# A change to a kernel

A Trainium2 kernel in Tile. Each change is traced through the code before it is run; then its result is given, and at the end why.

## The inputs

From the reference program:

~~~python
D_MODEL = 1024
BATCH = 1
SEQ = 512
DEPTH = 2
N_MIXERS = 2
D_PLE = 256
D_FF = 2816
RMS_EPS = 1e-6
SSD_EXPAND = 2
SSD_D_INNER = SSD_EXPAND * D_MODEL
SSD_HEAD_DIM = 64
SSD_HEADS = SSD_D_INNER // SSD_HEAD_DIM
SSD_GROUPS = 8
SSD_D_STATE = 128
SSD_CONV = 5
SSD_CHUNK = 128
SSD_BC = SSD_GROUPS * SSD_D_STATE
SSD_CONV_DIM = SSD_D_INNER + 4 * SSD_BC
SSD_IN_DIM = SSD_D_INNER + SSD_CONV_DIM + 2 * SSD_HEADS
GRID_W = 64
NA_HEAD_DIM = 64
NA_HEADS = D_MODEL // NA_HEAD_DIM
NA_WIN_ROWS = 8
NA_WIN_COLS = 16
NA_QBLOCK_COLS = 16
NA_KBLOCK_COLS = NA_QBLOCK_COLS + NA_WIN_COLS
NA_RPB_ROWS = 2 * NA_WIN_ROWS - 1
NA_RPB_COLS = 2 * NA_WIN_COLS - 1
N_SSD_LAYERS = (DEPTH + 1) // 2
N_NA_LAYERS = DEPTH // 2
kernel_name = "bidir_hybrid_ssd_natten_macaron"
~~~

The reference program's inputs, by name, type and shape:

~~~text
x: float32 [1, 512, 1024]
p: float32 [2, 1, 512, 256]
ffn1_norm: float32 [2, 1024]
ffn1_w_gu: float32 [2, 1024, 5632]
ffn1_w_down: float32 [2, 2816, 1024]
mix_norm: float32 [2, 1024]
ffn2_norm: float32 [2, 1024]
ffn2_w_gu: float32 [2, 1024, 5632]
ffn2_w_down: float32 [2, 2816, 1024]
ple_norm: float32 [2, 1024]
ple_w_gate: float32 [2, 1024, 1024]
ple_w_proj: float32 [2, 256, 1024]
ple_post_norm: float32 [2, 1024]
ssd_w_in: float32 [1, 1024, 8256]
ssd_conv_w: float32 [1, 5, 6144]
ssd_conv_b: float32 [1, 6144]
ssd_dt_bias: float32 [1, 2, 32]
ssd_a_log: float32 [1, 2, 32]
ssd_d: float32 [1, 32]
ssd_norm: float32 [1, 2048]
ssd_w_out: float32 [1, 2048, 1024]
na_w_qkv: float32 [1, 1024, 3072]
na_q_norm: float32 [1, 64]
na_k_norm: float32 [1, 64]
na_rpb: float32 [1, 16, 15, 31]
na_w_out: float32 [1, 1024, 1024]
~~~

## The kernel

This version passes the check below. Parts that the changes do not touch are left out, as marked.

~~~python
from contextlib import ExitStack
import concourse.bass as bass
import concourse.tile as tile
from concourse import mybir
from concourse._compat import with_exitstack
F32 = mybir.dt.float32
F32R = mybir.dt.float32r
I32 = mybir.dt.int32
AF = mybir.ActivationFunctionType
ALU = mybir.AluOpType
AX = mybir.AxisListType
P = 128
T = 512
D = 1024
KD = D // P
DEPTH = 2
FF = 2816
NF = FF // P
FIRST = ((0, 6), (6, 10), (10, 14), (14, 18), (18, 22))
OTHERS = ((0, 4), (4, 8), (8, 12), (12, 16), (16, 22))
HT = T // 2
EPS = 1e-6
NH = 32
NG = 8
NC = T // P
NEG = -1.0e30
SCRATCH = 1024
FILL = 12288 - 10016
C_G1, C_GM, C_G2, C_GP, C_GQ = 0, 16, 32, 48, 64
C_SN = 80
C_D = 96
C_CW = 112
C_CB = 352
C_DTB, C_NQ, C_NK = 400, 401, 402
C_N = 403
M_LE, M_GE, M_GT, M_LT, M_ID, M_BLK, M_SEL = 0, 128, 256, 384, 512, 640, 768
M_N = 896
KC0 = (0, 8, 24, 32)
VAR = (0, 1, 1, 2)
TURN = (0, 3, 1, 5, 2, 4, 6)
# ... lines 41 to 57 left out
def trunk(ctx, tc, A, out):
    nc = tc.nc
    v, s, g, te, sy = nc.vector, nc.scalar, nc.gpsimd, nc.tensor, nc.sync
    cp = ctx.enter_context(tc.tile_pool(name="cp", bufs=1))
    sp = ctx.enter_context(tc.tile_pool(name="sp", bufs=12))
    fp = ctx.enter_context(tc.tile_pool(name="fp", bufs=1))
    v.memset(fp.tile([P, FILL // 4], F32, name="fill")[:, :1], 0.0)
    wp = ctx.enter_context(tc.tile_pool(name="wp", bufs=4))
    bp = ctx.enter_context(tc.tile_pool(name="bp", bufs=1))
    ps = ctx.enter_context(tc.tile_pool(name="ps", bufs=2, space=bass.MemoryType.PSUM))
    dp = ctx.enter_context(tc.tile_pool(name="dp", bufs=1, space=bass.MemoryType.DRAM))
    uid = [0]
    def nm(t):
        uid[0] += 1
        return f"{t}{uid[0]}"
    def sm(shape, dt=F32):
        return sp.tile([P] + list(shape), dt, name=nm("sm"), tag="sm", bufs=12)
    def slot(tag, bufs):
        return lambda dt=F32: bp.tile([P, T], dt, name=nm(tag), tag=tag, bufs=bufs)
    hs, t2, sc, sq = slot("hs", 8), slot("t2", 7), slot("sc", 15), slot("sq", 4)
    def md(dt=F32):
        return bp.tile([P, 2, T], dt, name=nm("md"), tag="md", bufs=24)
    def xa(dt=F32R):
        return md(dt)
    def rt(dt=F32):
        return bp.tile([P, T], dt, name=nm("rt"), tag="rt", bufs=3)
    def bank(tag, bufs):
        return ps.tile([P, T], F32, name=nm("ps"), tag=tag, bufs=bufs)
    mm_bank = lambda: bank("mm", 5)
    px_bank = lambda: bank("px", 3)
    cst = cp.tile([P, C_N], F32, name="cst")
    h = [hs() for _ in range(KD)]
    msk = cp.tile([P, M_N], F32, name="msk")
    ones_d = cp.tile([P, P], F32, name="ones_d")
    v.memset(ones_d, 1.0 / D)
    mean = {}
    for scale in (1.0, 4.0, 0.5):
        mean[scale] = cp.tile([P, P], F32R, name=f"mean{len(mean)}")
        s.mul(out=mean[scale], in_=ones_d, mul=scale)
    idle = ps.tile([P, T], F32, name="idle", tag="px", bufs=3)
    for _ in range(14):
        te.matmul(out=idle[:, :P], lhsT=ones_d, rhs=ones_d, start=True, stop=True)
    warm = cp.tile([P, 1], F32, name="warm")
    ident = msk[:, M_ID:M_ID + P]
    def col(i):
        return cst[:, i:i + 1]
    def park(k):
        hd = dp.tile([P, T], F32, name=nm("hd"))
        sy.dma_start(out=hd, in_=h[k])
        h[k] = None
        return hd
    def fetch(k, hd):
        h[k] = hs()
        sy.dma_start(out=h[k], in_=hd)
# ... lines 112 to 119 left out
                def ahead(p, i_):
                    if i_ == 0:
                        yield "g", [gw[p - plain // 2, x, y] for x, y in ((1, 0), (0, 0), (1, 1), (0, 1))]
                    yield "s", (p, i_)
# ... lines 124 to 161 left out
    def load_unit():
        src, tag = loads.pop(0)
        raw = wp.tile([P, 1024], F32, name=nm("wr"), tag="wr", bufs=4) if tag == "wr" else wide()
        n = src.shape[-1]
        sy.dma_start(out=raw[:, :n], in_=src)
        raws.append((raw, n, tag))
        waiting[tag] += 1
    def take():
        if not raws:
            load_unit()
        raw, n, tag = raws.pop(0)
        waiting[tag] -= 1
        return raw, n
    def top_up():
        while loads and waiting[loads[0][1]] < {"wr": 3, "md": 2}[loads[0][1]]:
            load_unit()
    def split_raw(raw, n):
        hi = wp.tile([P, 1024], F32R, name=nm("wh"), tag="wh", bufs=3)
        splits.append(s.copy(out=hi[:, :n], in_=raw[:, :n]))
        lo = wp.tile([P, 1024], F32R, name=nm("wl"), tag="wl", bufs=3)
        v.tensor_sub(out=lo[:, :n], in0=raw[:, :n], in1=hi[:, :n])
        ready.append((hi, lo))
    def wide():
        return md().rearrange("p a b -> p (a b)")
# ... lines 186 to 213 left out
    def unit(last=False):
        while (not last or not ready) and len(ready) < 3 and prep_next():
            pass
        return ready.pop(0)
    def ahead(norm):
        with tc.issue_after(norm.ss.last.ins):
            for _ in range(4):
                prep_next()
    def part(xp, x, cols):
        return xp[x][:, cols] if isinstance(xp, tuple) else xp[:, x, cols]
    def gemm(pt, w, pairs, first=True, last=True, off=0, cols=slice(0, T), behind=False):
        hi, lo = w
        n = len(pairs)
        for k, xp in enumerate(pairs):
            sl = slice((off + k) * P, (off + k + 1) * P)
            m = te.matmul(out=pt, lhsT=hi[:, sl], rhs=part(xp, 0, cols), start=first and k == 0, stop=False)
            if behind and k == 0:
                tc.keep_in_program_order(m)
            te.matmul(out=pt, lhsT=hi[:, sl], rhs=part(xp, 1, cols), start=False, stop=False)
            gemm.last = te.matmul(out=pt, lhsT=lo[:, sl], rhs=part(xp, 0, cols), start=False,
                                  stop=last and k == n - 1)
# ... lines 235 to 252 left out
    def split(dst, src, gain):
        if gain is None:
            cast = s.copy(out=dst[:, 0, :], in_=src)
            split.low = v.tensor_sub(out=dst[:, 1, :], in0=src, in1=dst[:, 0, :])
        else:
            cast = s.activation(out=dst[:, 0, :], in_=src, func=AF.Copy, scale=gain)
            split.low = v.scalar_tensor_tensor(out=dst[:, 1, :], in0=src, scalar=gain, in1=dst[:, 0, :],
                                               op0=ALU.mult, op1=ALU.subtract)
        return cast
    def newton_rsqrt(m, y, a):
        v.tensor_scalar(out=y.bitcast(I32), in0=m.bitcast(I32), scalar1=1, scalar2=None, op0=ALU.arith_shift_right)
        v.tensor_scalar(out=y.bitcast(I32), in0=y.bitcast(I32), scalar1=-1, scalar2=0x5F3759DF,
                        op0=ALU.mult, op1=ALU.add)
        for _ in range(3):
            v.tensor_mul(out=a, in0=y, in1=y)
            v.scalar_tensor_tensor(out=a, in0=a, scalar=-0.5, in1=m, op0=ALU.mult, op1=ALU.mult)
            last = v.scalar_tensor_tensor(out=y, in0=a, scalar=1.5, in1=y, op0=ALU.add, op1=ALU.mult)
        return last
    def seeded_rsqrt(m, y, a):
        s.activation(out=y, in_=m, func=AF.Ln)
        s.activation(out=y, in_=y, func=AF.Exp, scale=-0.5)
        s.activation(out=a, in_=y, func=AF.Square)
        v.scalar_tensor_tensor(out=a, in0=a, scalar=-0.5, in1=m, op0=ALU.mult, op1=ALU.mult)
        v.scalar_tensor_tensor(out=y, in0=a, scalar=1.5, in1=y, op0=ALU.add, op1=ALU.mult)
    class SumSq:
        def __init__(self):
            self.acc = None
        def add(self, src, fast=False):
            q = sq()
            s.activation(out=q, in_=src, func=AF.Square)
            if self.acc is None:
                self.acc = q
            else:
                (v if fast else g).tensor_add(out=self.acc, in0=self.acc, in1=q)
        def begin(self, scale=1.0, eps=EPS, behind=None):
            self.scale, self.hi, self.lo = scale, sq(F32R), rt(F32R)
            cast = s.copy(out=self.hi, in_=self.acc)
            with tc.issue_after((behind or cast).ins):
                s.preload_act_table_set("natural_log_exp_and_others")
            self.last = v.scalar_tensor_tensor(out=self.lo, in0=self.acc, scalar=eps * D / (scale * P), in1=self.hi,
                                               op0=ALU.add, op1=ALU.subtract)
        def spread(self, follows=None):
# ... lines 295 to 301 left out
            if follows is not None:
                with tc.issue_after(square.ins):
                    s.preload_act_table(follows)
            v.scalar_tensor_tensor(out=a, in0=a, scalar=-0.5, in1=pt, op0=ALU.mult, op1=ALU.mult)
            v.scalar_tensor_tensor(out=y, in0=a, scalar=1.5, in1=y, op0=ALU.add, op1=ALU.mult)
            self.y = y
        def end(self):
            return self.y
    class Norm:
        def __init__(self, gain, alloc=xa):
            self.gain = gain
            self.alloc = alloc
            self.ss = SumSq()
            self.pairs = []
        def prep(self, k, count=True):
            pr = self.alloc()
            self.last_cast = split(pr, h[k], col(self.gain + k))
            self.pairs.append(pr)
            if count:
                self.count(k)
        def count(self, k, fast=False):
            self.ss.add(h[k], fast=fast or k == KD - 1)
        def begin(self, half=False):
            if half:
                self.ss.begin(4.0, 4.0 * EPS)
            else:
                self.ss.begin()
        def spread(self, follows):
            self.ss.spread(follows)
        def end(self):
            return self.ss.end()
    def ffn(norm, nxt, between=None, first=None, at=4):
        R = [None]
        mids = {}
        held = []
        def mid():
            norm.begin()
            ahead(norm)
# ... lines 340 to 373 left out
        def activate(f, pg, pu):
            gm = t2()
            v.tensor_mul(out=gm, in0=pg, in1=R[0])
            s.activation(out=gm, in_=gm, func=AF.Silu)
            um = t2()
            v.tensor_mul(out=um, in0=pu, in1=R[0])
            v.tensor_mul(out=um, in0=um, in1=gm)
            m = md(F32R)
            split(m, um, None)
            mids[f] = m
        xs = [[None] * 4 for _ in range(7)]
        spare = []
        def sc_r():
            return bp.tile([P, T], F32R, name=nm("sc"), tag="sc", bufs=15)
# ... lines 388 to 407 left out
            def room():
                if kk < 3:
                    return sc_r(), sc_r()
                m = md(F32R)
                return m[:, 0, :], m[:, 1, :]
# ... lines 413 to 447 left out
            def whole(to, more=False):
                for j in range(2):
                    o = to[:, j * HT:(j + 1) * HT]
                    if more:
                        v.tensor_add(out=o, in0=pt[j][:, HT:], in1=o)
                    else:
                        s.copy(out=o, in_=pt[j][:, HT:])
                    v.tensor_add(out=o, in0=pt[j][:, :HT], in1=o)
# ... lines 456 to 478 left out
        def halve(hl, x, c):
            x = x.rearrange("p (j t) -> p j t", j=2)
            s.copy(out=hl[0][:, :, c], in_=x)
            v.tensor_sub(out=hl[1][:, :, c], in0=x, in1=hl[0][:, :, c])
# ... lines 483 to 538 left out
        def finish():
            r3 = ss.end()
            for n in range(KD):
                pp[n] = (pp[n], r3)
        yield pp, (lambda: ss.begin(4.0, 4.0 * EPS)), ss.spread, finish
    def ple(l, norm, pp, nxt):
        halves = (slice(0, T // 2), slice(T // 2, T))
        def gate(n, pt, R, cs):
            if isinstance(pp[n], tuple):
                p_, r3 = pp[n]
                tc.keep_in_program_order(
                    v.scalar_tensor_tensor(out=p_, in0=p_, scalar=col(C_GQ + 8 * l + n), in1=r3, op0=ALU.mult,
                                           op1=ALU.mult))
                pp[n] = p_
            u = t2()[:, cs]
            v.tensor_mul(out=u, in0=pt, in1=R[:, cs])
            s.activation(out=u, in_=u, func=AF.Tanh)
            v.scalar_tensor_tensor(out=u, in0=u, scalar=1.0, in1=pp[n][:, cs], op0=ALU.add, op1=ALU.mult)
            v.tensor_add(out=h[n][:, cs], in0=h[n][:, cs], in1=u)
        R = None
        for n in range(KD):
# ... lines 560 to 578 left out
            if n == 1:
                R = norm.end()
# ... lines 581 to 585 left out
    def ssd(norm, nxt):
        ccw = cp.tile([P, 288], F32, name="ccw")
        v.tensor_scalar(out=ccw, in0=cst[:, C_CW:C_CW + 288], scalar1=0.5, scalar2=None, op0=ALU.mult)
        ea = cp.tile([P, 64], F32, name="ea")
        sy.dma_start(out=ea, in_=A["alog"].to_broadcast([P, 64]))
        ones_t = cp.tile([P, P], F32, name="ones_t")
# ... lines 592 to 601 left out
        R = norm.end()
# ... lines 603 to 607 left out
        cdec = cp.tile([P, 3, 2, 32], F32, name="cdec")
        crow = dp.tile([2, NH, T], F32, name="crow")
        vrow = dp.tile([2, NH, T], F32, name="vrow")
# ... lines 611 to 665 left out
            def lines(to, x):
                for c in range(NC):
                    sy.dma_start(out=to[:, :, cs(c)].rearrange("d h t -> h d t"),
                                 in_=rowt[c * 32:(c + 1) * 32, x:x + 256].rearrange("h (d t) -> h d t", d=2))
# ... lines 670 to 673 left out
        ydram = dp.tile([16, P, T], F32, name="ydram")
        ss = SumSq()
        def conv(src, ct, dst):
            a = t2()
            w = lambda j: ccw[:, j * 48 + ct:j * 48 + ct + 1]
            conv.tap = s.activation(out=a, in_=src, func=AF.Identity, scale=w(2), bias=ccw[:, 240 + ct:241 + ct])
            for j in (0, 1, 3, 4):
                o = j - 2
# ... lines 682 to 684 left out
            th = t2()
            with tc.issue_after(steps.log.ins):
                conv.tanh = s.activation(out=th, in_=a, func=AF.Tanh)
            v.scalar_tensor_tensor(out=dst, in0=th, scalar=1.0, in1=a, op0=ALU.add, op1=ALU.mult)
        def project(gi):
            bt, ct_, xt, zt = md(), md(), md(), md()
            cts = (16 + gi, 32 + gi, 24 + gi, 40 + gi, 2 * gi, 2 * gi + 1)
            dsts = (bt[:, 0], bt[:, 1], ct_[:, 0], ct_[:, 1], xt[:, 0], xt[:, 1])
            due = []
            for i in range(8):
                raw = gi == 0 and i < 3
                if gi == 0 and i == 0:
                    pt = pt0
                else:
                    pt, w = mm_bank(), unit()
                    c = 6 if gi == 0 and i == 6 else KD
                    gemm(pt, w, (norm.pairs if raw else xn)[:c], last=c == KD)
                    if c < KD:
                        with tc.issue_after(gemm.last.ins):
                            next(sizes)
                        gemm(pt, w, xn[c:], first=False, off=c)
                if gi > 1 and i == 0:
                    yield
                if i < 6:
                    if raw:
                        xb = t2()
                        v.tensor_mul(out=xb, in0=pt, in1=R)
                        pt = xb
                    due.append((pt, cts[i], dsts[i]))
                while len(due) > (2 if gi == 0 and i < 5 else 0):
                    conv(*due.pop(0))
                if i > 5:
                    th = t2()
                    s.activation(out=th, in_=pt, func=AF.Tanh, scale=0.5)
                    v.scalar_tensor_tensor(out=zt[:, i - 6, :], in0=th, scalar=1.0, in1=pt, op0=ALU.add, op1=ALU.mult)
                yield bt, ct_, xt, zt
        def bc4(ap):
            return ap.unsqueeze(2).to_broadcast([P, 4, 64])
        def f4(ap):
            return ap.rearrange("p (a b) -> p a b", a=4)
        cs = lambda c: slice(c * P, (c + 1) * P)
        def expo(gi, j):
            hd, dr = 4 * gi + j // 2, j % 2
            cb = hs()
            sy.dma_start(out=cb, in_=crow[dr, hd:hd + 1, :].to_broadcast([P, T]))
            e = sc()
            for c in range(NC):
                s.activation(out=e[:, cs(c)], in_=cb[:, cs(c)], func=AF.Relu, scale=-1.0,
                             bias=cum[:, dr, c, hd:hd + 1])
            for c in range(NC):
                s.activation(out=e[:, cs(c)], in_=e[:, cs(c)], func=AF.Exp, scale=-1.0,
                             bias=dtk[:, c, 64 + dr * 32 + hd:65 + dr * 32 + hd])
            return e
        def spaced(j):
            with tc.issue_after(conv.tap.ins):
                return expo(0, j)
        def scan(gi, bt, ct_, xt, zt, e0):
            h0 = 4 * gi
            es = list(e0)
            def need(n):
                while len(es) <= min(7, n + (gi == 0)):
                    es.append(spaced(len(es)) if gi == 0 else expo(gi, len(es)))
            def masked(j):
                g.tensor_mul(out=es[j], in0=es[j], in1=cbm[j % 2])
                if j % 2:
                    g.tensor_add(out=es[j - 1], in0=es[j - 1], in1=es[j])
            tok = []
            for c in range(NC):
                pt = px_bank() if c % 2 == 0 else mm_bank()
                srcs = [xt[:, 0], xt[:, 1]] + [bt[:, dr] for dr in range(2) if c != 3 - 3 * dr]
                w_ = P * len(srcs)
                for i, src in enumerate(srcs):
                    te.transpose(out=pt[:, cs(i)], in_=src[:, cs(c)], identity=ident)
                if c % 2 == 0:
                    tk = md()
                copied[:] = [s.copy(out=tk[:, c % 2, :w_], in_=pt[:, :w_])]
                tok.append(tk[:, c % 2, :])
            if gi == NG - 1:
                yield
            cbm = []
            for dr in range(2):
                pt = (mm_bank if gi and dr == 0 else px_bank)()
                for c in range(NC):
                    te.matmul(out=pt[:, cs(c)], lhsT=bt[:, dr, cs(c)], rhs=ct_[:, dr, cs(c)], start=True, stop=True)
                m = sc()
                mk = (M_LE, M_GE)[dr]
                v.tensor_mul(out=m.rearrange("p (c q) -> p c q", c=NC), in0=pt.rearrange("p (c q) -> p c q", c=NC),
                             in1=msk[:, mk:mk + P].unsqueeze(1).to_broadcast([P, NC, P]))
                cbm.append(m)
            need(1)
            yield
            xds = []
            for st in range(3):
                xd = sc()
                for dr in range(2):
                    c = st if dr == 0 else 3 - st
                    dl = slice(dr * 256, (dr + 1) * 256)
                    g.tensor_mul(out=f4(xd[:, dl]), in0=f4(tok[c][:, :256]), in1=bc4(dte[:, dr, c, h0:h0 + 4]))
                xds.append(xd)
            masked(0)
            masked(1)
            need(2)
            masked(2)
            yield
            final = gi == NG - 1
            need(3)
            masked(3)
            if final:
                need(4)
                masked(4)
            yield
            prev = []
            for st in range(3):
                if st % 2 == 0:
                    pv = md()
                dst = pv[:, st % 2, :]
                xd = xds[st]
                pt = px_bank()
                for dr in range(2):
                    c = st if dr == 0 else 3 - st
                    dl = slice(dr * 256, (dr + 1) * 256)
                    te.matmul(out=pt[:, dl], lhsT=tok[c][:, 256 + P * (st and dr):384 + P * (st and dr)], rhs=xd[:, dl],
                              start=True, stop=True)
                if st == 0:
                    s.copy(out=dst, in_=pt)
                else:
                    for dr in range(2):
                        dl = slice(dr * 256, (dr + 1) * 256)
                        v.tensor_mul(out=f4(dst[:, dl]), in0=f4(prev[-1][:, dl]), in1=bc4(cdec[:, st, dr, h0:h0 + 4]))
                    v.tensor_add(out=dst, in0=dst, in1=pt)
                prev.append(dst)
            for j in (5, 6) if final else (4,):
                need(j)
                masked(j)
            yield
            def within(j):
                pd = px_bank()
                for c in range(NC):
                    for hh in range(2):
                        o = (2 * j + hh) * 64
                        te.matmul(out=pd[hh * 64:(hh + 1) * 64, cs(c)], lhsT=tok[c][:, o:o + 64],
                                  rhs=es[4 * j + 2 * hh][:, cs(c)], start=c == 0, stop=c == NC - 1)
                y = sc()
                v.scalar_tensor_tensor(out=y, in0=xt[:, j, :], scalar=col(C_D + 2 * gi + j), in1=pd,
                                       op0=ALU.mult, op1=ALU.add)
                return y
            def across(j):
                res = []
                for dr in range(2):
                    po = (px_bank, mm_bank)[dr]()
                    vb = hs()
                    for hh in range(2):
                        hd = h0 + 2 * j + hh
                        sy.dma_start(out=vb[hh * 64:(hh + 1) * 64, :],
                                     in_=vrow[dr, hd:hd + 1, :].to_broadcast([64, T]))
                    cc = (1, 2, 3) if dr == 0 else (0, 1, 2)
                    for c in cc:
                        st = c - 1 if dr == 0 else 2 - c
                        o = dr * 256 + j * P
                        te.matmul(out=po[:, cs(c)], lhsT=prev[st][:, o:o + P], rhs=ct_[:, dr, cs(c)],
                                  start=True, stop=True)
                    rg = slice(cc[0] * P, (cc[-1] + 1) * P)
                    v.tensor_mul(out=vb[:, rg], in0=po[:, rg], in1=vb[:, rg])
                    res.append((rg, vb))
                return res
            def gated(j, y, parts):
                for rg, vb in parts:
                    g.tensor_add(out=y[:, rg], in0=y[:, rg], in1=vb[:, rg])
                def finish():
                    v.tensor_mul(out=y, in0=y, in1=zt[:, j, :])
                    ss.add(y)
                    if gi == NG - 1:
                        late.append(y)
                    else:
                        sy.dma_start(out=ydram[2 * gi + j], in_=y)
                if gi == NG - 1:
                    finish()
                else:
                    pending.append(finish)
            if final:
                y = within(0)
                need(7)
                masked(7)
                yield
                gated(0, y, across(0))
                parts = across(1)
                yield
                gated(1, within(1), parts)
                yield
                return
            need(5)
            masked(5)
            yield
            need(6)
            masked(6)
            yield
            need(7)
            masked(7)
            parts = [across(j) for j in range(2)]
            yield
            ys = [within(j) for j in range(2)]
            for j in range(2):
                gated(j, ys[j], parts[j])
            yield
        late, pending = [], []
        rows = {}
        def row(k, pr):
            if k in rows:
                return rows.pop(k)
            yt = pr[:, 1, :].bitcast(F32)
            sy.dma_start(out=yt, in_=ydram[k])
            return yt
        def early_rows():
            for k in range(6):
                rows[k] = t2()
                sy.dma_start(out=rows[k], in_=ydram[k])
            for k in (6, 7):
                held_[k] = md(F32R)
                rows[k] = row(k, held_[k])
        def later_rows():
            for k in range(8, 14):
                rows[k] = t2()
                sy.dma_start(out=rows[k], in_=ydram[k])
        held_, row_cast, casts = {}, [], {}
        copied = []
        def pairs_of(ks):
            res = []
            for k in ks:
                pr = held_.pop(k) if k in held_ else md(F32R)
                yt = row(k, pr) if k < 14 else late[k - 14]
                cast = casts[k] = split(pr, yt, col(C_SN + k))
                if k < 6:
                    row_cast[:] = [cast, split.low]
                res.append(pr)
            return res
        parts = []
        def out_half():
            two = [(mm_bank(), unit()) for _ in range(2)]
            for d in range(KD):
                if d < 2:
                    for k in range(4 * d, 4 * d + 4):
                        for pt, w in two:
                            gemm(pt, w, prs[k:k + 1], first=k == 0, last=k == 7, off=k)
                    done_ = [pt for pt, _ in two] if d else []
                else:
                    done_ = [mm_bank()]
                    gemm(done_[0], unit(), prs)
                for pt in done_:
                    if len(parts) % 2 == 0:
                        m = md()
                    s.copy(out=m[:, len(parts) % 2, :], in_=pt)
                    parts.append(m[:, len(parts) % 2, :])
                yield
        sizes = steps()
        for i, cur in enumerate(project(0)):
            if i == 1:
                next(sizes)
        e0 = [expo(0, 0)]
        next(sizes)
        def count(gi, i):
            if gi == NG - 1:
                return 1
            if gi:
                return int(0 < i < 7)
            return (0, 0, 1, 1, 1, 1, 2, 1)[i]
        before = None
        for gi in range(NG):
            beside = project(gi + 1) if gi + 1 < NG else out_half()
            sn = scan(gi, *cur, e0)
            if gi == NG - 1:
                prs = pairs_of(range(2))
                next(before)
                next(sn)
                prs += pairs_of(range(2, 8))
            if gi:
                if gi < NG - 1:
                    next(beside)
                    next(before)
                next(sn)
            for i, r in enumerate(beside):
                cur = r
                while pending:
                    with tc.issue_after((row_cast if gi == NG - 1 else copied)[0].ins):
                        if gi == NG - 1:
                            with tc.issue_after(row_cast[1].ins):
                                pending.pop(0)()
                        else:
                            pending.pop(0)()
                if gi == 0 and i == 1:
                    e0.append(spaced(1))
                for _ in range(count(gi, i)):
                    next(sn, None)
                if i == 1 and gi == NG - 1:
                    later_rows()
                if i == 5 and gi == NG - 2:
                    early_rows()
                if i == 6 and gi + 1 < NG:
                    e0 = [expo(gi + 1, 0)]
            before = sn
        prs = pairs_of(range(8, 16))
        ss.begin(0.5, 4.0 * EPS, casts[15])
        for d in range(KD):
            pt, w = mm_bank(), unit(d == KD - 1)
            gemm(pt, w, prs[:1], last=False)
            if d == 0:
                ss.spread()
                r2 = ss.end()
            old = sc()
            sy.dma_start(out=old, in_=hd[d])
            gemm(pt, w, prs[1:], first=False, off=1)
            h[d] = hs()
            u = t2()
            grid = "p (r c) -> p r c"
            by_column = h[d].rearrange("p (c r) -> p r c", c=64)
            if d < KD - 1:
                v.tensor_add(out=u, in0=pt, in1=parts[d])
                v.tensor_mul(out=u, in0=u, in1=r2)
                v.tensor_add(out=by_column, in0=old.rearrange(grid, c=64), in1=u.rearrange(grid, c=64))
            else:
                v.tensor_mul(out=u, in0=parts[d], in1=r2)
                v.tensor_add(out=by_column, in0=old.rearrange(grid, c=64), in1=u.rearrange(grid, c=64))
                w = t2()
                v.tensor_mul(out=w.rearrange("p (c r) -> p r c", c=64), in0=pt.rearrange(grid, c=64),
                             in1=r2.rearrange(grid, c=64))
                v.tensor_add(out=h[d], in0=h[d], in1=w)
            nxt(d)
    def attention(norm, nxt):
        hd = [park(k) for k in range(KD)]
        gqk = cp.tile([P, 1], F32, name="gqk")
        v.scalar_tensor_tensor(out=gqk, in0=col(C_NQ), scalar=0.125, in1=col(C_NK), op0=ALU.mult, op1=ALU.mult)
        kz, stacked = [], {}
        R = None
        sel_ = sc(F32R)
        sel = sel_[:, :P]
        s.copy(out=sel, in_=msk[:, M_SEL:M_SEL + P])
        def stack(src, a):
            kt = md(F32R)
            for x in range(2):
                sy.dma_start(out=kt[x * 64:(x + 1) * 64].bitcast(F32), in_=src[a * 64:(a + 1) * 64])
            return kt
        unlaid = []
        def lay(j, kn):
            if j < 2:
                stacked[j] = [stack(kn.bitcast(F32), a) for a in range(2)]
            else:
                kz[j] = dp.tile([P, 2, T], F32, name=nm("kd"))
                sy.dma_start(out=kz[j], in_=kn.bitcast(F32))
        def keys(js):
            nonlocal R
            raw, sq_, wait = [], [], []
            for j in js:
                if j == 7:
                    yield
                if j == 0:
                    pts = [mm_bank(), mm_bank()]
                    side_by_side(pts, norm.pairs, norm.begin, 7)
                    wait += enumerate(pts)
                if j < 2:
                    continue
                pt = mm_bank()
                if j == 2:
                    w = unit()
                    norm.spread(None)
                    R = norm.end()
                    gemm(pt, w, norm.pairs)
                else:
                    gemm(pt, unit(), norm.pairs)
                if j == 4:
                    yield
                wait.append((j, pt))
                while wait:
                    i, p = wait.pop(0)
                    if i % 2 == 0:
                        kt = md()
                    kj = kt[:, i % 2, :]
                    v.tensor_mul(out=kj, in0=p, in1=R)
                    q, qh, ql = t2(), sc(F32R), sc(F32R)
                    s.activation(out=q, in_=kj, func=AF.Square)
                    s.copy(out=qh, in_=q)
                    g.tensor_sub(out=ql, in0=q, in1=qh)
                    sq_ += [(i, qh), (i, ql)]
                    raw.append(kj)
            yield
            kst = px_bank()
            with tc.issue_after(gemm.last.ins):
                for n, (j, q) in enumerate(sq_):
                    o = 16 * j + 2 * js[0]
                    te.matmul(out=kst[:8], lhsT=sel[:, o:o + 8], rhs=q, start=n == 0, stop=n == 7)
                m, rk, ra = sc(), sc(), sc()
                v.tensor_scalar(out=m[:8], in0=kst[:8], scalar1=EPS, scalar2=None, op0=ALU.add)
            yield
            seeded_rsqrt(m[:8], rk[:8], ra[:8])
            rkd = dp.tile([8, T], F32, name=nm("rkd"))
            sy.dma_start(out=rkd, in_=rk[:8])
            yield
            for i in range(4):
                rb = sc()
                for a in range(2):
                    r_ = slice(a * 64, (a + 1) * 64)
                    sy.dma_start(out=rb[r_], in_=rkd[2 * i + a:2 * i + a + 1, :].to_broadcast([64, T]))
                if js[0]:
                    yield
                v.scalar_tensor_tensor(out=rb, in0=raw[i], scalar=gqk, in1=rb, op0=ALU.mult, op1=ALU.mult)
                kn = md(F32R)
                split(kn, rb, None)
                j = js[0] + i
                kz.append(None)
                if j == 0 or j > 3:
                    lay(j, kn)
                else:
                    unlaid.append((j, kn))
                if js[0]:
                    yield
            yield
        made = {}
        def half_gemm(pt, w, half):
            gemm(pt, w, norm.pairs[4 * half:4 * half + 4], first=half == 0, last=half == 1, off=4 * half,
                 behind=True)
        def project(j):
            bt, bu = md().rearrange("p x (y k) -> p (x y) k", y=2), sq().rearrange("p (x k) -> p x k", x=2)
            sy.dma_start(out=bt, in_=A["bias"][j, :, :4, :])
            sy.dma_start(out=bu, in_=A["bias"][j, :, 4:, :])
            bias = [[(bt[:, n] if n < 4 else bu[:, n - 4]) for n in range(3 * a, 3 * a + 3)] for a in range(2)]
            pt, w = mm_bank(), unit()
            half_gemm(pt, w, 0)
            yield
            half_gemm(pt, w, 1)
            qb = t2()
            v.tensor_mul(out=qb, in0=pt, in1=R)
            qq = sc()
            s.activation(out=qq, in_=qb, func=AF.Square)
            qs = [bp.tile([P, T], F32R, name=nm("hs"), tag="hs", bufs=8) for _ in range(2)]
            s.copy(out=qs[0], in_=qb)
            v.tensor_sub(out=qs[1], in0=qb, in1=qs[0])
            qk = []
            for a in range(2):
                r_ = slice(a * 64, (a + 1) * 64)
                qt = bp.tile([P, T], F32R, name=nm("hs"), tag="hs", bufs=8)
                for x in range(2):
                    c_ = slice(x * 64, (x + 1) * 64)
                    sy.dma_start(out=qt[c_].bitcast(F32), in_=qs[x][r_].bitcast(F32))
                qk.append((qt, stacked.get(j, [None] * 2)[a] or stack(kz[j], a)))
            while unlaid:
                lay(*unlaid.pop(0))
            yield
            pt, w = mm_bank(), unit()
            half_gemm(pt, w, 0)
            pq = px_bank()
            for b in range(4):
                te.matmul(out=pq[:, 2 * b:2 * b + 2], lhsT=qq[:, b * P:(b + 1) * P], rhs=msk[:, M_BLK:M_BLK + P:64],
                          start=True, stop=True)
            mq, rq = sm([8]), sm([8])
            v.tensor_scalar(out=mq, in0=pq[:, :8], scalar1=EPS, scalar2=None, op0=ALU.add)
            newton_rsqrt(mq, rq, sm([8]))
            yield
            half_gemm(pt, w, 1)
            vt = t2()
            v.tensor_mul(out=vt, in0=pt, in1=R)
            made[j] = (bias, qk, rq, vt)
            yield
        opr = [None] * 8
        def attend(j):
            bias, qk, rq, vt = made.pop(j)
            st, pT = {}, {}
            def scores(bs):
                pscore = [px_bank() for _ in range(2)]
                for n, b in enumerate(bs):
                    for (qt, kt), p in zip(qk, pscore):
                        for y in range(2):
                            te.matmul(out=p[:, n * 256:(n + 1) * 256], lhsT=qt[:, b * P:(b + 1) * P],
                                      rhs=kt[:, y, KC0[b] * 8:KC0[b] * 8 + 256], start=y == 0 and n == 0,
                                      stop=y == 1 and n == 1)
                for n, b in enumerate(bs):
                    soften(b, [p[:, n * 256:(n + 1) * 256] for p in pscore])
            def soften(b, pscore):
                x = st[b] = sc()
                for a in range(2):
                    sl = slice(a * 256, (a + 1) * 256)
                    v.scalar_tensor_tensor(out=x[:, sl], in0=pscore[a], scalar=rq[:, 2 * b + a:2 * b + a + 1],
                                           in1=bias[a][VAR[b]], op0=ALU.mult, op1=ALU.add)
                mx, su = sm([2]), sm([2])
                v.tensor_reduce(out=mx, in_=x.rearrange("p (a k) -> p a k", a=2), axis=AX.X, op=ALU.max)
                v.tensor_scalar(out=mx, in0=mx, scalar1=-1.0, scalar2=None, op0=ALU.mult)
                for a in range(2):
                    sl = slice(a * 256, (a + 1) * 256)
                    s.activation(out=x[:, sl], in_=x[:, sl], func=AF.Exp, bias=mx[:, a:a + 1],
                                 accum_out=su[:, a:a + 1])
                v.reciprocal(out=su, in_=su)
                for a in range(2):
                    sl = slice(a * 256, (a + 1) * 256)
                    if a:
                        v.tensor_scalar(out=x[:, sl], in0=x[:, sl], scalar1=su[:, a:a + 1], scalar2=None, op0=ALU.mult)
                    else:
                        s.activation(out=x[:, sl], in_=x[:, sl], func=AF.Copy, scale=su[:, a:a + 1])
            vk_ = md()
            def values(half):
                pv = px_bank()
                for i in range(4):
                    b, u = 2 * half + i // 2, i % 2
                    k0 = KC0[b] * 8 + u * P
                    te.transpose(out=pv[:, i * P:(i + 1) * P], in_=vt[:, k0:k0 + P], identity=ident)
                s.copy(out=vk_[:, half, :], in_=pv)
            vk = vk_.rearrange("p x (i d) -> p (x i) d", d=P)
            def turn(b):
                pp = (px_bank, mm_bank)[b % 2]()
                x = st.pop(b)
                for i in range(4):
                    te.transpose(out=pp[:, i * P:(i + 1) * P], in_=x[:, i * P:(i + 1) * P], identity=ident)
                y = pT[b] = sc()
                s.copy(out=y, in_=pp)
            def weigh(po):
                for b in range(3, -1, -1):
                    y = pT.pop(b)
                    for u in range(2):
                        for a in range(2):
                            i = 2 * a + u
                            te.matmul(out=po[a * 64:(a + 1) * 64, b * P:(b + 1) * P],
                                      lhsT=vk[:, 2 * b + u, a * 64:(a + 1) * 64], rhs=y[:, i * P:(i + 1) * P],
                                      start=b == 3 and u == 0, stop=b == 0 and u == 1)
# ... lines 1204 to 1219 left out
        def out_start():
            for d in range(4):
                pt, w = mm_bank(), unit()
                gemm(pt, w, opr[:3], last=False, behind=True)
                yield
                gemm(pt, w, opr[3:6], first=False, last=False, off=3, behind=True)
                outs.append((pt, w))
                yield
# ... lines 1228 to 1261 left out
    begun = [(loads.pop(0)[0], wp.tile([P, 1024], F32, name=nm("wr"), tag="wr", bufs=4)) +
# ... lines 1263 to 1267 left out
    def half(x):
        return slice(512 * x, 512 * x + 512)
    def bring(u, x):
        sy.dma_start(out=begun[u][1][:, half(x)], in_=begun[u][0][:, half(x)])
    def cut(u, x):
        src, raw, hi, lo = begun[u]
        cast = s.copy(out=hi[:, half(x)], in_=raw[:, half(x)])
        v.tensor_sub(out=lo[:, half(x)], in0=raw[:, half(x)], in1=hi[:, half(x)])
        return cast
# ... lines 1277 to 1290 left out
    def first(pts, pairs):
# ... lines 1292 to 1303 left out
        prep_next()
        with tc.issue_after(splits[-1].ins):
            for k in range(KD):
                n.count(k, True)
# ... lines 1308 to 1323 left out
def prepare(inp):
    import numpy as np
    def units(w):
        k, n = w.shape[0] // P, w.shape[1] // P
        return w.reshape(k, P, n, P).transpose(2, 1, 0, 3).reshape(n, P, k * P)
# ... lines 1329 to 1348 left out
    order = [64]
    for gi in range(NG):
        order += [32 + gi, 48 + gi, 40 + gi, 56 + gi, 16 + 2 * gi, 17 + 2 * gi, 2 * gi, 2 * gi + 1]
    o["w_in"] = wi[order]
# ... lines 1353 to 1399 left out
def kernel(**inputs):
# ... lines 1401 to 1405 left out
    A = {k[3:-5]: nc.dram_tensor(k, a.shape, mybir.dt.from_np(a.dtype), kind="ExternalInput").ap()
         for k, a in arrays.items()}
    out = nc.dram_tensor("out_0_dram", (P, KD, T), F32, kind="ExternalOutput").ap()
    with tile.TileContext(nc) as tc:
        trunk(tc, A, out)
    r = run_bass_kernel_spmd(nc, [arrays], core_ids=[0])
# ... lines 1412 to 1414 left out
~~~

## The check

Each version is built for the chip and then run in the instruction-level simulator with its race detector on. The run must end, and the outputs must be finite and agree with the reference within bounds. A version can fail by a data race, a semaphore race, a deadlock, NaN or inf, wrong values, a read of memory that it has not written, or a refusal by the build. The simulator fills memory that was never written with NaN and refuses most reads of bytes that still belong to an earlier tile. Tile gives a tile its slot at its first write; tiles of one tag take their slots in the order in which the code first writes them, while other ready work may be reordered; a deadlock over slots is found when the kernel is built.

## Change 1, to the kernel above

~~~diff
--- before.py
+++ after.py
@@ -939,7 +939,8 @@
         for i, cur in enumerate(project(0)):
             if i == 1:
                 next(sizes)
-        e0 = [expo(0, 0)]
+        with tc.issue_after(conv.tanh.ins):
+            e0 = [expo(0, 0)]
         next(sizes)
         def count(gi, i):
             if gi == NG - 1:
@@ -974,7 +975,7 @@
                     e0.append(spaced(1))
                 for _ in range(count(gi, i)):
                     next(sn, None)
-                if i == 1 and gi == NG - 1:
+                if i == 0 and gi == NG - 1:
                     later_rows()
                 if i == 5 and gi == NG - 2:
                     early_rows()
~~~

### Trace

1. The diff, hunk by hunk.
   - Hunk 1: `e0 = [expo(0, 0)]` moves under `tc.issue_after(conv.tanh.ins)`. It touches one "hs" tile (`cb`), one "sc" tile (`e`), a read of `crow`, and eight ScalarE activations.
   - Hunk 2: at `gi == NG - 1`, `later_rows()` runs after trip i=0 of `out_half` rather than i=1. It touches six "t2" tiles (7 slots), `rows[8..13]`, reads of `ydram[8..13]`, and the order of sync DMAs.

2. Hunk 1: is `conv.tanh` defined, and which instruction is it? In `project(0)`, `due` drains above length 2 while i<5. Entries 0, 1 and 2 fill at i=0..2. The first `conv` runs at i=3, the second at i=4, and at i=5 the limit is 0, so the remaining four run. `project(0)` is then run to its end by the `for`. `conv.tanh` is therefore the tanh of `cts[5]`, created before `expo`. The name closes.

3. Which instructions get the edge? It goes to those on the tanh's engine: four Relu and four Exp activations. The broadcast `sy.dma_start(out=cb, ...)` gets none and still waits on its own data. ScalarE keeps the order it is issued in, so the NoSync edge needs no semaphore. The reads of `cb`, `cum` and `dtk` keep their data waits.

4. Can the edge close a cycle? The tanh would have to need something that `expo(0,0)` releases. It reads `a` and writes `th`, both "t2", and must follow `steps.log`. `expo` holds or reads "hs", "sc", `cum` and `dtk`, no "t2" that it allocates. The last conv's source is an "mm" bank and its destination half of an md tile. The `expo` activations read neither. `e` now gets its slot later, and later "sc" tiles queue behind it, but they come later in code than the tanh. The producers of `cum` and `dtk` are in `steps`, which is left out; its two earlier `next(sizes)` calls keep their places, and the third stays outside the `with`. No printed line closes a cycle.

5. Do values change? Same operands and functions. Tanh lies before Relu/Exp either way in code; a different table-load order changes no result.

6. Hunk 2: are `ydram[12]` and `ydram[13]` written before the moved read? They come from the `finish` closures of group 6, appended by `gated` in the last segment of `scan(6)`. That scan has eight yields: after need(1), masked(2), masked(3), prev plus masked(4), masked(5), masked(6), across, and gated. At gi=6 `next(sn)` takes one. `count(6, i)` gives 1 for i=1..6, six more, so seven. At gi=7 `next(before)` inside the `prs` block takes the eighth and fills `pending` with two closures. The loop body at i=0 runs `while pending:` first, issuing `sy.dma_start(out=ydram[2 * gi + j], in_=y)` for 12 and 13. Only then comes `later_rows()`. Write precedes read in code at i=0 too, and Tile tracks the dependence on the `ydram` tile with a semaphore. Rows 8..11 came from groups 4 and 5, drained at i=0 of groups 5 and 6.

7. Late binding: the closures use their own scan's `gi` (6) and `j` as a parameter of `gated`, so the rows are really 12 and 13.

8. "t2" slots. `early_rows` at gi=6, i=5 takes six for rows 0..5. Project trips 6 and 7 each take a `th` through the seventh in turn. At gi=7 `pairs_of(range(2))` and `pairs_of(range(2, 8))` emit all splits of rows 0..5 before the loop, so every reader is in code before `later_rows`. Between i=0 and i=1, `out_half` uses mm banks, weight tiles and md, and `scan(7)` uses sc, hs and md: no "t2". The "t2" first-write order is exactly unchanged.

9. Could the earlier sync DMAs block what they need? Row loads wait on the splits of rows 0..5 and on the group-6 finishes. Those finishes have edges to `row_cast[0]` and `row_cast[1]`, the k=5 split pair. They also need `across` loads of `vrow`, all issued earlier. Loads now behind the rows serve weight units of d≥1 and `expo(7, 4)` onward; neither feeds a row's producer. This is delay, not a cycle.

10. Dictionary state: `rows` lost keys 0..7 through `row`'s pop, so 8..13 collide with nothing. `pairs_of(range(8, 16))` still finds 8..13 there and 14, 15 in `late`. The i==0 test fires once.

11. Weighing: both hunks only reorder. The riskiest access is the read of `ydram[12]` and `[13]` one trip earlier, closed by `while pending:` running ahead of it in the same trip. The remaining doubt is the slots in unseen `steps` under the new ScalarE edge. The forecast is a pass.

Verdict before the run: it passes the check (chance of passing: 88 in 100).

### Result

The version passed the check.

## Why change 1 passed

A near version produced NaN or inf:

~~~text
NonfiniteError: ydram_3517 has 65536 nan elements, 100%
~~~

From that version to this one:

~~~diff
--- before.py
+++ after.py
@@ -940,5 +940,6 @@
             if i == 1:
                 next(sizes)
-        e0 = [expo(0, 0)]
+        with tc.issue_after(conv.tanh.ins):
+            e0 = [expo(0, 0)]
         next(sizes)
         def count(gi, i):
@@ -957,5 +958,4 @@
                 next(sn)
                 prs += pairs_of(range(2, 8))
-                later_rows()
             if gi:
                 if gi < NG - 1:
@@ -976,4 +976,6 @@
                 for _ in range(count(gi, i)):
                     next(sn, None)
+                if i == 0 and gi == NG - 1:
+                    later_rows()
                 if i == 5 and gi == NG - 2:
                     early_rows()
~~~

The place most easily broken is the earlier read of `ydram[12]` and `ydram[13]`. Their writers are the group 6 `finish` closures, which `gated` only appends to `pending`. Scan 6 has eight segments: one `next(sn)`, six from `count`, and the last from `next(before)` at the start of group 7. That last step creates the closures but does not issue `sy.dma_start(out=ydram[2 * gi + j], in_=y)`. The loop `while pending:` issues it in trip i == 0, and `later_rows()` comes after that loop in the same trip. The reads thus follow the writes in code, and Tile orders accesses by that order.

The near version called `later_rows()` right after `prs += pairs_of(range(2, 8))`. The closures were then still pending, so the loads of rows 12 and 13 preceded any write of those tiles' bytes. Its message fits: 65536 elements is one whole row of 128 by 512, all NaN. The message does not say which row; 12 or 13 is likely, as rows 8 to 11 had been stored in earlier groups. The deciding rule comes from the code's order and from the checker filling unwritten memory with NaN. The `conv.tanh` edge is in both diffs and does not bear on the fault.

On a chip. No chip run of this version is shown, and a pass in the simulator leaves that open.

The trace in hindsight. The forecast was right. Step 6 decided it, with eight segments and the drain before the read, and both recount correctly. Step 2 is false in "The first `conv` runs at i=3" and "the remaining four run": `due` holds three at i=2, so convs run at i=2, 3 and 4, and three at i=5; the last is still `cts[5]`. Step 9 is false in "`expo(7, 4)` onward": trip i=1 runs `need(3)` first, so `expo(7, 3)` is already behind the rows. It is also false in "weight units of d≥1": trip 0 takes two units and the next is taken at d=2. Step 4 rested on the left-out `steps`; the pass settles its slot doubt for the build.

To carry over. When a read of a DRAM row is moved earlier among generators, find where the deferred closure that stores the row is actually called, not where it is appended, and check that this call precedes the read in code.
